# A change to a kernel

A Trainium2 kernel in Tile. Each change is traced through the code before it is run; then its result is given, and at the end why.

## The inputs

From the reference program:

~~~python
D_MODEL = 1024
BATCH = 1
SEQ = 1024
DEPTH = 1
D_MIX = D_MODEL
ATT_HEADS = 8
HEAD_DIM = 64
D_ATT = ATT_HEADS * HEAD_DIM
D_CONV = D_MIX - D_ATT
DILATED_PATTERNS = ((128, 1), (512, 4), (2048, 16))
ROPE_THETA = 500000.0
ROT_DIM = HEAD_DIM // 4
CONV_WIDTH = 31
N_MEM = 256
XATT_HEADS = 4
XATT_HEAD_DIM = D_MODEL // XATT_HEADS
D_FF = 4 * D_MODEL
D_IN = 3 * D_ATT + 2 * D_CONV
EPS = 1e-6
NEG_INF = -1e30
GRID_W = 64
N_ATT_HEADS = 8
ATT_HEAD_DIM = 64
D_ATT_2 = N_ATT_HEADS * ATT_HEAD_DIM
WIN_H_MAX = 8
WIN_W = 16
Q_BLOCK_W = 16
KV_BLOCK_W = Q_BLOCK_W + WIN_W
N_COL_BLOCKS = GRID_W // Q_BLOCK_W
D_REC = D_MODEL
N_REC_BLOCKS = 16
REC_BLOCK = D_REC // N_REC_BLOCKS
CONV_W = 4
LRU_C = 8.0
N_DIR = 2
D_FF_2 = 4 * D_MODEL
D_IN_2 = 3 * D_ATT_2 + 2 * D_REC + 2 * D_MODEL
SPLITS = [int(v) for v in np.cumsum([D_ATT_2, D_ATT_2, D_ATT_2, D_REC, D_REC, D_MODEL])]
_drawn_inputs = setup_inputs
def setup_inputs(seed=0):
    out = dict(first_inputs(seed))
    for name, value in second_inputs(seed + 1).items():
        if name != "x":
            out[name + "_2"] = value
    return out
def setup_inputs(seed=0):
    import zlib
    import numpy as np
    out = dict(_drawn_inputs(seed))
    spreads = {}
    factors = {'norm_mix_g': 4.801,
     'conv_ln_g': 3.589,
     'conv_ln_b': 3.203,
     'norm_x_g': 8.0,
     'norm_mem_g': 8.0,
     'norm_mlp_g': 7.876,
     'rpb_2': 56.895,
     'b_rg_a_2': 28.092,
     'b_rg_i_2': 8.0}
    for name, (base, spread) in spreads.items():
        noise = np.random.default_rng([zlib.crc32(name.encode()), seed]).standard_normal(out[name].shape)
        drawn = base * np.exp(spread * noise) if base else spread * noise
        out[name] = __import__('jax').numpy.asarray(drawn.astype(out[name].dtype))
    for name, factor in factors.items():
        out[name] = (out[name] * factor).astype(out[name].dtype)
    return out
~~~

## The kernel

This version passes the check below. Parts that the changes do not touch are left out, as marked.

~~~python
import math
from collections import deque
from contextlib import ExitStack
import concourse.bass as bass
import concourse.tile as tile
from concourse import mybir
from concourse.masks import make_identity
F32 = mybir.dt.float32
F32R = mybir.dt.float32r
I32 = mybir.dt.int32
BF16 = mybir.dt.bfloat16
AF = mybir.ActivationFunctionType
ALU = mybir.AluOpType
AX = mybir.AxisListType.X
PSUM = bass.MemoryType.PSUM
DRAM = bass.MemoryType.DRAM
P = 128
S = 1024
D = 1024
KT = D // P
NT = S // P
EPS = 1e-6
NEG = -1e30
NW = 12
def fp(ap):
    return ap.bitcast(F32)
class Builder:
    def __init__(self, tc, ctx, ins, out):
        self.tc, self.nc, self.i, self.out = tc, tc.nc, ins, out
        pool = lambda name, **kw: ctx.enter_context(tc.tile_pool(name=name, **kw))
        self.cpool = pool("const", bufs=1)
        self.sm = pool("sm", bufs=8)
        self.slots = pool("slots", bufs=1)
# ... lines 34 to 36 left out
        self.ps2 = pool("ps2", bufs=2, space=PSUM)
# ... lines 38 to 42 left out
        self.banks = 2
        self.added = {}
        self.bg = deque()
    def nm(self, s="t"):
        self.n += 1
        return f"{s}{self.n}"
    def layout(self, ff):
        self.stage.close()
        pool = lambda name, bufs: self.stage.enter_context(self.tc.tile_pool(name=name, bufs=bufs, reuse_waits="tile"))
        self.ff = ff
        if ff == "down":
            self.kpool = [pool("ffd0", 1)]
            self.keeps = [self.kpool[0].tile([P, 2, 512], F32, tag=f"k{q}", name=self.nm("keep")) for q in range(2)]
# ... lines 56 to 59 left out
            self.keeps += [self.kpool[1].tile([P, 2, 512], F32, tag=f"k{q}", name=self.nm("keep")) for q in range(2, 9)]
# ... lines 61 to 70 left out
    def pr(self, name="pr"):
        return (self.prpool if self.ff else self.wk).tile([P, 384], F32, tag="pr", name=self.nm(name), bufs=3)
    def slot(self, i, shape=(P, 1024), dt=F32, name="sl"):
        return self.slots.tile(list(shape), dt, tag=f"s{i}", name=self.nm(name))
    def mm(self):
        self.nmm += 1
        tag = ("mm", "pv", "sc")[self.nmm % self.banks] if self.wide else "mm"
        return self.ps2.tile([P, 512], F32, tag=tag, name=self.nm("mm"))
    def pv(self):
        return self.ps2.tile([P, 512], F32, tag="pv", name=self.nm("pv"))
    def sc(self):
        return self.ps2.tile([P, 512], F32, tag="sc", name=self.nm("sc"))
    def tp(self):
        return self.ps2.tile([P, 512], F32, tag="tp", name=self.nm("tp"))
    def t2k(self, shape=(P, 512), dt=F32):
        return self.wk.tile(list(shape), dt, tag="t2k", name=self.nm("t2k"), bufs=12 if self.ff else 4)
    def ev(self, shape=(P, 512), dt=F32):
        return self.wk.tile(list(shape), dt, tag="ev", name=self.nm("ev"), bufs=2)
    def small(self, n=1, tag="s1", bufs=None):
        return self.sm.tile([P, n], F32, tag=f"{tag}_{n}", name=self.nm("sm"), bufs=bufs or (4 if n < 8 else 2))
    def pump(self, us, after=None):
        with ExitStack() if after is None else self.tc.issue_after(after.ins):
            while self.bg and us > 0:
                cost, fn = self.bg.popleft()
                fn()
                us -= cost
    def drain(self):
        self.pump(1e9)
    def split(self, hi, lo, src, scale=None, eng=None):
        nc = self.nc
        if scale is None:
            nc.scalar.activation(hi, src, AF.Copy)
            (eng or nc.vector).tensor_tensor(out=lo, in0=src, in1=fp(hi), op=ALU.subtract)
        else:
            nc.scalar.activation(hi, src, AF.Copy, scale=scale)
            nc.vector.scalar_tensor_tensor(
                out=lo, in0=src, scalar=scale, in1=fp(hi), op0=ALU.mult, op1=ALU.subtract
            )
    def wtile(self, shape, dt=F32R, name="w"):
        return self.wpool.tile(list(shape), dt, tag="w", name=self.nm(name))
    def w_s(self, *parts):
        tiles = []
        for hf in range(2):
            raw = self.rpool.tile([P, 4, 256], F32, tag="raw", name=self.nm("raw"))
# ... lines 115 to 125 left out
        def get(k, c0, c1):
            hi, lo = tiles[k // 4]
            return hi[:, k % 4, c0:c1], lo[:, k % 4, c0:c1]
        return get
    def w_t(self, w):
        raw = self.rpool.tile([P, 1024], F32, tag="raw", name=self.nm("raw"))
        self.wq.dma_start(out=raw, in_=w)
        hi, lo = self.wtile([P, 1024]), self.wtile([P, 1024])
        self.split(hi, lo, raw)
        return hi, lo
    def mm3(self, ps, pairs):
        nc = self.nc
        n = len(pairs)
        for i, ((sh, sl), (mh, ml)) in enumerate(pairs):
            nc.tensor.matmul(ps, sh, mh, start=(i == 0), stop=False)
            nc.tensor.matmul(ps, sh, ml, start=False, stop=False)
            self.last = nc.tensor.matmul(ps, sl, mh, start=False, stop=(i == n - 1))
    def halves(self, *slots, nk=KT, name="x"):
        n = nk // 2
        res = []
        for s in slots:
            hi = [self.slot(s[q], (P, 2, 512), F32R, name + "h") for q in range(n)]
            lo = [self.slot(s[n + q], (P, 2, 512), F32R, name + "l") for q in range(n)]
            res.append([(hi[k // 2][:, k % 2, :], lo[k // 2][:, k % 2, :]) for k in range(nk)])
        return res
    def gemm_s(self, w, c0, xT, evac, js=(0, 1)):
# ... lines 152 to 165 left out
        with self.tc.high_priority(offset=400):
            for j in js:
                evac(j, pj[j])
    def tok(self, xT, t):
        o = (t % 4) * P
        return [tuple(a[:, o : o + P] for a in x) for x in xT[t // 4]]
    def down(self, h, ts, chunk, ws, tok0=0, scale=None):
        part = lambda c, t: c[:, t * P - tok0 : t * P - tok0 + P] if not isinstance(c, list) else c[t // 4][:, t % 4 * P : t % 4 * P + P]
        for t in ts:
# ... lines 175 to 190 left out
    def transposes(self, dst, srcs):
        for i, s in enumerate(srcs):
            self.nc.tensor.transpose(dst[:, i * P : (i + 1) * P], s, self.ident)
    def rsqrt(self, v, n=1):
        nc = self.nc
        r, t, hv = (self.small(8, f"rs{i}", bufs=4)[:, :n] for i in range(3))
        ts = lambda o, a, s1, s2, p0, p1: nc.vector.tensor_scalar(out=o, in0=a, scalar1=s1, scalar2=s2, op0=p0, op1=p1)
        tt = lambda o, a, q: nc.vector.tensor_tensor(out=o, in0=a, in1=q, op=ALU.mult)
        ts(t.bitcast(I32), v.bitcast(I32), 1, None, ALU.logical_shift_right, ALU.bypass)
        ts(r.bitcast(I32), t.bitcast(I32), -1.0, float(0x5F3759DF), ALU.mult, ALU.add)
        ts(hv, v, -0.5, None, ALU.mult, ALU.bypass)
        for _ in range(3):
            if n == 1:
                nc.vector.scalar_tensor_tensor(out=t, in0=hv, scalar=r, in1=r, op0=ALU.mult, op1=ALU.mult)
            else:
                tt(t, r, hv)
                tt(t, t, r)
            nc.vector.scalar_tensor_tensor(out=r, in0=t, scalar=1.5, in1=r, op0=ALU.add, op1=ALU.mult)
        return r
    def mean_sq(self, out, src, junks=None):
        nc = self.nc
        for t, x in enumerate(src):
            junk = junks[t] if junks else self.t2k((P, 1024), BF16)
            nc.scalar.activation(junk, x, AF.Square, accum_out=out[:, t : t + 1])
        nc.vector.tensor_scalar(out=out, in0=out, scalar1=1.0 / D, scalar2=EPS, op0=ALU.mult, op1=ALU.add)
    def rms(self, src, junks=None):
        ms = self.small(8, "ms", bufs=4)[:, : len(src)]
        self.mean_sq(ms, src, junks)
        return self.rsqrt(ms, len(src))
    def to_T(self, srcs, g0, g, xT, ahead=400):
        o = (g0 % 4) * P
        with self.tc.high_priority(offset=ahead):
            for k in range(KT):
                ps = self.sc() if k % 2 else self.tp()
                self.transposes(ps, [y[:, k * P : (k + 1) * P] for y in srcs])
                hi, lo = xT[g0 // 4][k]
                self.split(hi[:, o : o + 256], lo[:, o : o + 256], ps[:, :256], scale=g[:, k : k + 1])
    def norm_T(self, src, g, xT, n):
        nc = self.nc
        for t0 in range(0, len(src), n):
            xs = src[t0 : t0 + n]
            r = self.rms(xs)
            for t, x in enumerate(xs):
                nc.vector.tensor_scalar(out=x, in0=x, scalar1=r[:, t : t + 1], scalar2=None, op0=ALU.mult)
            for g0 in range(0, len(xs), 2):
                self.to_T(xs[g0 : g0 + 2], t0 + g0, g, xT)
    def raw_T(self, h, g, xT):
        for g0 in range(0, 4, 2):
            self.to_T(h[g0 : g0 + 2], g0, g, xT)
        def rest():
            for g0 in range(4, NT, 2):
                self.to_T(h[g0 : g0 + 2], g0, g, xT, 100)
        self.bg.append((0, rest))
        ms = self.small(NT, "rms8")
        self.mean_sq(ms, h)
        return ms
    def columns(self, name, rows, eng):
        nc = self.nc
        n = sum(r.shape[0] for r in rows)
        raw = self.pr("raw")[:, :P]
# ... lines 251 to 254 left out
        ps = self.tp()
        nc.tensor.transpose(ps[:, :n], raw[:n, :], self.ident[:n, :n])
        t = self.cpool.tile([P, n], F32, name=name)
# ... lines 258 to 263 left out
    def consts(self):
# ... lines 265 to 277 left out
        self.conv_w = c.tile([P, 124], F32, name="conv_wh")
        nc.vector.tensor_scalar(out=self.conv_w, in0=cw, scalar1=0.5, scalar2=None, op0=ALU.mult)
        self.clg_h = c.tile([P, 4], F32, name="clg_h")
        nc.vector.tensor_scalar(out=self.clg_h, in0=self.cln_g, scalar1=0.5, scalar2=None, op0=ALU.mult)
        self.clb_h = c.tile([P, 4], F32, name="clb_h")
        nc.vector.tensor_scalar(out=self.clb_h, in0=self.cln_b, scalar1=0.5, scalar2=None, op0=ALU.mult)
        self.rope = c.tile([P, 2, 8, 8], F32, name="rope")
        nc.gpsimd.dma_start(out=self.rope, in_=i["c_rope"])
def mem_norm(b):
    nc = b.nc
    raw = []
    for t in range(2):
        r = b.slot(29 + t, name="mem")
        nc.sync.dma_start(out=r, in_=b.i["mem"][0, t * P : (t + 1) * P, :])
        raw.append(r)
    tl = [b.slot(20 + n, (P, 4, 256), F32R, "memT") for n in range(4)]
    memT = [(tl[k // 4][:, k % 4, :], tl[2 + k // 4][:, k % 4, :]) for k in range(KT)]
    b.norm_T(raw, b.g_mem, [memT], 2)
    return memT
# ... lines 297 to 313 left out
def mix_part(b):
    nc, i = b.nc, b.i
    w_in = i["w_in"][0]
    b.xk_d = b.dram.tile([4, P, 2, 2, 256], F32, name="xk_d")
    b.xv_d = b.dram.tile([4, P, 2, 2, 256], F32, name="xv_d")
    b.wlo = nc.gpsimd
    xc = i["x"][0].rearrange("(l c) d -> c l d", c=4)
    raw = [b.slot(16 + t, name="x") for t in range(NT)]
# ... lines 322 to 329 left out
    xT = b.halves(range(0, 8), range(8, 16))
# ... lines 331 to 335 left out
        def first():
            acc[m] = b.slot(16 + m, name="acc")
            nc.scalar.activation(acc[m], u[m], AF.Identity, scale=w(15), bias=b.conv_b[:, m : m + 1])
        def tap(k):
            d = k - 15
            lo, hi = max(0, -d), S - max(0, d)
            nc.vector.scalar_tensor_tensor(
                out=acc[m][:, lo:hi], in0=u[m][:, lo + d : hi + d], scalar=w(k), in1=acc[m][:, lo:hi],
                op0=ALU.mult, op1=ALU.add,
            )
# ... lines 346 to 358 left out
                def ev_g(j, ps, m=m):
                    nc.scalar.activation(th[m][:, j * 512 : j * 512 + 512], ps, AF.Tanh, scale=0.5)
                def ev_a(j, ps, m=m):
                    o = u[m].rearrange("p (l c) -> p c l", c=4)[:, 2 * j : 2 * j + 2, :]
                    v3 = lambda a: a.rearrange("p (c l) -> p c l", c=2)
                    nc.vector.scalar_tensor_tensor(
                        out=o, in0=v3(th[m][:, j * 512 : j * 512 + 512]), scalar=1.0, in1=v3(ps),
                        op0=ALU.add, op1=ALU.mult,
                    )
# ... lines 368 to 375 left out
    b.v_d = b.dram.tile([S, 512], F32, name="v_d")
# ... lines 377 to 385 left out
    b.qk_d = b.dram.tile([4, 4, P, S], F32, name="qk_d")
# ... lines 387 to 409 left out
            def stage(p=p, half=half, y=y):
                sl = slice(half * 512, half * 512 + 512)
                for isk in range(2):
                    ps = b.tp()
                    b.transposes(ps, [y[:, t4, isk * P : isk * P + P] for t4 in range(4)])
                    hi, lo = b.t2k(dt=F32R), b.t2k(dt=F32R)
                    b.split(hi, lo, ps, scale=None if isk else 0.125)
                    for s, a in enumerate((hi, lo)):
                        nc.sync.dma_start(out=b.qk_d[p, 2 * isk + s, :, sl], in_=fp(a))
# ... lines 419 to 453 left out
    b.at_d = b.dram.tile([2, 2, 2, P, 2, 512], F32, name="at_d")
    last = []
    def result(p, j, put):
        if p < 3:
            hl = [b.t2k(dt=F32R) for _ in range(2)]
            put(*hl)
            for s in range(2):
                nc.sync.dma_start(out=b.at_d[s, j, p // 2, :, p % 2, :], in_=fp(hl[s]))
            return
        if not last:
            last.extend(b.slot(26 + s, (P, 2, 512), F32R, "att") for s in range(2))
        put(*(a[:, j, :] for a in last))
# ... lines 466 to 493 left out
def dilated_pair(b, p, masks, result):
# ... lines 495 to 498 left out
    def load_head(hh):
        f0, g0 = hh * 64, 64 - hh * 64
        qc[hh] = b.slot((13, 5)[hh], dt=F32R, name="qc")
        kz[hh] = b.wtile([P, 1024]) if hh else b.slot(4, dt=F32R, name="kz")
        kx[hh] = b.slot(6 + hh, dt=F32R, name="kx")
        for dst, own, other in ((qc[hh], 0, 1), (kz[hh], 2, 3), (kx[hh], 3, 2)):
            ld(dst[f0 : f0 + 64, :], own, f0, 64)
            ld(dst[g0 : g0 + 64, :], other, f0, 64)
# ... lines 507 to 516 left out
    O = [b.slot(26 + 2 * (p % 2) + kind, (P, 8, 2, 64), name="o") for kind in range(2)]
# ... lines 518 to 550 left out
        def values(pt, kb):
            if kb == 0 and t % 4 == 0:
                pvs[0] = b.pv().rearrange("p (u n) -> p u n", u=4)
            pv = pvs[0]
            nc.tensor.matmul(pv[:, t % 4, 0:96], pt[:, kb, :], vs[kb][:, vo : vo + 96], start=(kb == 0), stop=(kb == 1))
            if kb == 1 and t % 4 == 3:
                nc.scalar.copy(out=O[kind][:, t - 3 : t + 1, hh, :], in_=pv[:, :, f0 - vo : f0 - vo + 64])
        return scores, values
    attend(b, [unit(hh, kind, t) for hh in range(2) for kind in (1, 0) for t in range(8)], 2, lambda: b.pump(1.2))
    tt = lambda o, a, c, op: nc.vector.tensor_tensor(out=o, in0=a, in1=c, op=op)
    sB, e, wt, wc = (b.small(32, n, bufs=1) for n in ("sB", "un", "wt", "wc"))
    M = b.small(16, "unM", bufs=1)
# ... lines 563 to 586 left out
    for j in range(2):
        at = b.t2k()
        ps = b.tp()
# ... lines 590 to 593 left out
        ps = b.tp()
# ... lines 595 to 597 left out
        result(p, j, lambda hi, lo: b.split(v3(hi), v3(lo), at.rearrange("p (c l) -> p l c", c=4)))
def softmax_probs(b, sc, msk, nm, den, n):
    pr = b.pr("pr")[:, :n]
    b.nc.vector.tensor_tensor_reduce(
        out=sc, in0=sc, in1=msk, scale=-1.0, scalar=3e38, op0=ALU.add, op1=ALU.min, accum_out=nm
    )
    b.nc.scalar.activation(pr, sc, AF.Exp, scale=-1.0, bias=nm, accum_out=den)
    return pr
def transposed(b, pr, nb, on_act):
    tp = b.tp()
    for q in range(nb):
        b.nc.tensor.transpose(tp[:, q * P : q * P + P], pr[:, q * P : q * P + P], b.ident)
        yield
    pt = b.wk.tile([P, 3, P], F32, tag="pt", name=b.nm("pt"), bufs=3)[:, :nb, :]
    src = tp[:, : nb * P].rearrange("p (q n) -> p q n", q=nb)
    if on_act:
        b.nc.scalar.copy(out=pt, in_=src)
    else:
        b.nc.vector.tensor_copy(out=pt, in_=src)
    yield pt
# ... lines 618 to 635 left out
    b.banks = 2
    xT = b.halves(range(0, 8), range(8, 16))
    rr = b.rsqrt(b.raw_T(h, b.g_x, xT), NT)
    lru_consts(b)
    pend = None
# ... lines 641 to 648 left out
        def proj(j):
            xq[j] = tuple(b.slot(24 + (j * 2 + s), (P, 2, 512), F32R, "xq") for s in range(2))
            for m in range(2):
                b.gemm_s(
                    w, m * P, xT, lambda j_, ps: b.split(xq[j_][0][:, m, :], xq[j_][1][:, m, :], ps, scale=0.0625), js=(j,)
                )
                b.drain()
# ... lines 656 to 678 left out
        def values(pT):
            oh, ol = (b.slot(28 + s, (P, 2, 512), F32R, "xo") for s in range(2))
            for m in range(2):
                ps = b.mm()
                b.mm3(ps, [((xv[:, kb, 0, m * P : m * P + P], xv[:, kb, 1, m * P : m * P + P]), pT[kb]) for kb in range(2)])
                b.split(oh[:, m, :], ol[:, m, :], ps)
            return [(oh[:, m, :], ol[:, m, :]) for m in range(2)]
# ... lines 686 to 694 left out
        pend = (values(p1), wo)
    b.down(h, range(4, 8), *pend, tok0=512)
def ff_part(b, h, g, w_up, w_down, side=()):
    b.layout("up")
    hid = b.dram.tile([32, P, S], F32, name=b.nm("hid_d"))
    h_d = b.dram.tile([S, D], F32, name=b.nm("h_d"))
    ff_up(b, h, g, w_up, hid, h_d, side)
    b.layout("down")
    return ff_down(b, h_d, hid, w_down)
def ff_up(b, h, g, w_up, hid, h_d, side):
    nc = b.nc
    side = deque(side)
    tt = lambda o, x, y, op: nc.vector.tensor_tensor(out=o, in0=x, in1=y, op=op)
    def weights(c):
        raw = [b.rpool.tile([P, 4, 256], F32, tag="raw", name=b.nm("wr")) for _ in range(2)]
        for k in range(2):
            b.wq.dma_start(
                out=raw[k],
                in_=w_up[k * 512 : (k + 1) * 512, c * 256 : (c + 1) * 256].rearrange("(k p) n -> p k n", p=P),
            )
        blk = lambda f, k: raw[k][:, :, f * P : (f + 1) * P]
        L = {}
        def part(i, src):
            t = (b.wpool2 if i in (1, 2, 5) else b.wpool).tile([P, 2, 4, P], F32R, tag="w", name=b.nm("w"))
            b.split(t[:, 0], t[:, 1], src)
            L[i] = t[:, 0], t[:, 1]
        s1 = b.t2k((P, 4, P)) if c else b.slot(30, (P, 4, P), name="s")
        part(1, blk(0, 0))
        part(2, blk(0, 1))
        tt(s1, blk(1, 0), blk(1, 1), ALU.add)
        part(5, s1)
        tt(blk(1, 0), blk(0, 0), blk(1, 0), ALU.subtract)
        tt(s1, s1, blk(0, 0), ALU.subtract)
        part(6, s1)
        tt(blk(0, 1), blk(0, 1), s1, ALU.subtract)
        part(3, blk(0, 1))
        part(7, blk(1, 0))
        part(4, blk(1, 1))
        return L
    W = {0: weights(0)}
    r2at = (28, 29, 30, 20)
    tags = {1: range(0, 4), 2: range(4, 8), 3: range(8, 12), 5: range(12, 16), 6: range(24, 28), 7: range(16, 20), 4: r2at}
    X = {i: [None] * 4 for i in tags}
    def xpart(i, k, src):
        t = b.slot(tags[i][k], (P, 2, 512), F32R, "x")
        b.split(t[:, 0], t[:, 1], src)
        X[i][k] = t[:, 0], t[:, 1]
    def normed(t0):
        out = []
        for t in range(t0, t0 + 4):
            if t % 2 == 0:
                ys = [b.slot(12 + t + q, name="xn") for q in range(2)]
                r = b.rms(h[t : t + 2], ys)
            y = ys[t % 2]
            nc.vector.tensor_scalar(out=y, in0=h[t], scalar1=r[:, t % 2 : t % 2 + 1], scalar2=None, op0=ALU.mult)
            nc.gpsimd.dma_start(out=h_d[t * P : (t + 1) * P, :], in_=h[t])
            out.append(y)
        return out
    def turned(xn, k, at):
        r = b.slot(at, (P, 2, 512), name="r")
        for n in range(2):
            ps = (b.tp, b.sc)[n]()
            kk = k + 4 * n
            b.transposes(ps, [y[:, kk * P : (kk + 1) * P] for y in xn])
            nc.scalar.activation(r[:, n], ps, AF.Copy, scale=g[:, kk : kk + 1])
        return r[:, 0], r[:, 1]
    r1 = []
    with b.tc.high_priority(offset=400):
        xn = normed(0)
        for k in range(4):
            r1.append(turned(xn, k, 8 + k))
            xpart(1, k, r1[k][0])
            xpart(2, k, r1[k][1])
    def second():
        with b.tc.high_priority(offset=400):
            xn = normed(4)
            pairs = [b.slot(21 + q, (P, 2, 512), name="t") for q in range(2)]
            ts = [pairs[k // 2][:, k % 2] for k in range(4)]
            r2 = []
            for k in range(4):
                r2.append(turned(xn, k, r2at[k]))
                tt(ts[k], r2[k][0], r1[k][0], ALU.subtract)
                xpart(5, k, ts[k])
            for k in range(4):
                tt(ts[k], r2[k][1], ts[k], ALU.subtract)
                xpart(6, k, ts[k])
            for k in range(4):
                tt(ts[k], r1[k][1], ts[k], ALU.subtract)
            for k in range(4):
                xpart(3, k, r2[k][1])
            for k in range(4):
                tt(r2[k][0], r2[k][1], r2[k][0], ALU.subtract)
                xpart(7, k, r2[k][0])
            for k in range(4):
                xpart(4, k, ts[k])
    banks, sums = {}, {}
    def product(c, i):
        bank = {1: "a", 2: "a", 5: "b", 3: "b", 6: "c", 7: "c", 4: "c"}[i]
        opens = i in (1, 5, 6)
        if opens:
            banks[c, bank] = b.ps2.tile([P, 512], F32, tag={"a": "mm", "b": "pv", "c": "sc"}[bank], name=b.nm("ff"))
        ps = banks[c, bank]
        wh, wl = W[c][i]
        for k in range(4):
            xh, xl = X[i][k]
            for q, (l, r) in enumerate(((wh, xh), (wh, xl), (wl, xh))):
                b.last = nc.tensor.matmul(
                    ps, l[:, k, :], r, start=(opens and k == 0 and q == 0), stop=(k == 3 and q == 2), skip_group_check=True
                )
        with b.tc.high_priority(offset=400):
            if i == 1:
                sums[c, 1] = b.t2k()
                nc.scalar.copy(out=sums[c, 1], in_=ps)
                return
            if i in (5, 6):
                sums[c, i] = b.t2k()
                tt(sums[c, i], ps, sums[c, 1], ALU.add)
                return
            o = b.t2k()
            if i == 2:
                nc.scalar.activation(o, ps, AF.Relu)
                tt(o, o, o, ALU.mult)
            else:
                tt(o, ps, sums[c, {3: 6, 7: 5, 4: 1}[i]], ALU.add)
                nc.vector.scalar_tensor_tensor(out=o, in0=o, scalar=0.0, in1=o, op0=ALU.max, op1=ALU.mult)
            f, j = {2: (0, 0), 3: (0, 1), 7: (1, 1), 4: (1, 0)}[i]
            nc.gpsimd.dma_start(out=hid[2 * c + f, :, j * 512 : (j + 1) * 512], in_=o)
    W[1] = weights(1)
    second()
    order = [(c, i) for i in (1, 2, 5, 6, 3, 7) for c in (0, 1)] + [(0, 4)]
    for c in range(2, 15):
        order += [(c, 1), (c - 1, 4)] + [(c, i) for i in (5, 6, 2, 3, 7)]
    order += [(15, 1), (14, 4), (15, 2)] + [(15, i) for i in (5, 6, 3, 7, 4)]
    work = None
    for c, i in order:
        if i == 1 and 1 <= c < 15:
            W[c + 1] = W.get(c + 1) or weights(c + 1)
            work = side.popleft() if side else None
            if work:
                work[0]()
        product(c, i)
        if i == 6 and work:
            work[1]()
            work = None
def ff_down(b, h_d, hid, w_down):
    nc = b.nc
    C = 16
    tt = lambda o, x, y, op: nc.vector.tensor_tensor(out=o, in0=x, in1=y, op=op)
    lsrc = lambda i, k, c: hid[2 * c + k, :, i * 512 : (i + 1) * 512]
    rsrc = lambda k, n, c: w_down[(2 * c + k) * P : (2 * c + k + 1) * P, n * 512 : (n + 1) * 512]
    def kept(tile):
        ts = [tile(q) for q in range(C // 2)]
        return [ts[c // 2][:, c % 2, :] for c in range(C)]
    slot = lambda i: b.slot(i, (P, 2, 512), name="keep")
    A = kept(slot)
    B = kept(lambda q: slot(8 + q))
    Z = kept(lambda q: slot(24 + q) if q < 7 else b.keeps[8])
    Y = kept(lambda q: b.keeps[q])
    h = [b.slot(16 + t, name="h") for t in range(NT)]
    flow = {}
    state = {"dma": None}
    def dma(dst, src):
        with ExitStack() if state["dma"] is None else b.tc.issue_after(state["dma"].ins):
            state["dma"] = nc.sync.dma_start(out=dst, in_=src)
    def stream(key, src):
        flow[key] = b.xpool.tile([P, 512], F32, tag="x", name=b.nm("x"))
        dma(flow[key], src)
    def residual(c):
        if c % 2 == 0:
            t = c // 2
            dma(h[t], h_d[t * P : (t + 1) * P, :])
    sub, add = ALU.subtract, ALU.add
    prods = [
        dict(s1=[(0, lambda c: lsrc(0, 0, c))], keep=[(A, lambda c: rsrc(0, 0, c))], left=0, right=A,
             to=((0, 0), (0, 1), (1, 0), (1, 1))),
        dict(keep=[(B, lambda c: lsrc(1, 0, c)), (Z, lambda c: lsrc(1, 1, c)), (Y, lambda c: rsrc(0, 1, c))],
             sums=[(Z, B, Z, add), (A, Y, A, sub)], left=Z, right=A, to=((0, 1), (1, 1))),
        dict(s0=[(1, lambda c: lsrc(0, 0, c)), (2, lambda c: rsrc(1, 1, c))],
             sums=[(B, 1, B, sub), (Y, 2, Y, sub)], left=B, right=Y, to=((1, 0), (1, 1))),
        dict(s0=[(3, lambda c: lsrc(0, 0, c))], keep=[(B, lambda c: rsrc(1, 1, c))],
             sums=[(Z, Z, 3, sub), (A, B, A, sub)], left=Z, right=A, to=((0, 1), (1, 0), (1, 1))),
        dict(keep=[(Y, lambda c: lsrc(0, 1, c))], sums=[(Z, Y, Z, sub)], left=Z, right=B, to=((0, 1),)),
        dict(keep=[(Z, lambda c: rsrc(1, 0, c))], left=Y, right=Z, to=((0, 0),)),
        dict(s1=[(4, lambda c: lsrc(1, 1, c))], sums=[(A, Z, A, sub)], left=4, right=A, to=((1, 0),)),
    ]
    steps = [(p, c) for p in prods for c in range(C)]
    at = lambda x, c: x[c] if isinstance(x, list) else flow[x, c]
    parts = {}
    def loads(n, what):
        if n < len(steps):
            p, c = steps[n]
            for key, src in p.get(what, ()):
                if what == "keep":
                    dma(key[c], src(c))
                else:
                    stream((key, c), src(c))
    def sums(n):
        if n < len(steps):
            p, c = steps[n]
            for o, x, y, op in p.get("sums", ()):
                tt(at(o, c), at(x, c), at(y, c), op)
    def divide(n):
        if n < len(steps):
            p, c = steps[n]
            res = []
            for s, (x, pool) in enumerate(((p["left"], b.wpool), (p["right"], b.rpool))):
                if n >= len(steps) - LAST:
                    t = last_parts[2 * (len(steps) - 1 - n) + s]
                else:
                    t = pool.tile([P, 2, 512], F32R, tag="part", name=b.nm("part"))
                b.split(t[:, 0], t[:, 1], at(x, c))
                res.append((t[:, 0], t[:, 1]))
            parts[n] = res
    KEEP, FLOW, SUM, FLOW1, PART, LAST = 13, 11, 8, 5, 2, 3
    last_parts = []
    pend = deque()
    for n in range(-KEEP, len(steps)):
# ... lines 912 to 918 left out
        if n >= 0:
            for _ in range(-(-len(pend) // (C - n % C))):
                pend.popleft()()
        if 0 <= n + PART < len(steps) - LAST:
            divide(n + PART)
        if len(steps) - LAST <= n + LAST < len(steps):
            if not last_parts:
                last_parts += [b.slot(q, (P, 2, 512), F32R, "part") for q in (24, 25, 30)]
                last_parts += [
                    b.kpool[q > 1].tile([P, 2, 512], F32R, tag=f"k{q}", name=b.nm("part")) for q in (0, 1, 8)
# ... lines 929 to 933 left out
        if c == 0:
            ps = [
                b.ps2.tile([P, 512], F32, tag=(("mm", "tp"), ("sc", "pv"))[n // C % 2][q % 2], name=b.nm("fd")) for q in range(4)
            ]
        def products(n, q, c):
            (lh, ll), (rh, rl) = parts[n]
            sl = slice(q * P, (q + 1) * P)
            for x, (l, r) in enumerate(((lh, rh), (lh, rl), (ll, rh))):
                last = nc.tensor.matmul(ps[q], l[:, sl], r, start=(c == 0 and x == 0), stop=(c == C - 1 and x == 2))
            return last
        if n < len(steps) - LAST:
            with b.tc.issue_after(b.last.ins):
                for q in range(4):
                    last = products(n, q, c)
            b.last = last
        elif n == len(steps) - LAST:
            for q in range(4):
                with b.tc.issue_after(b.last.ins):
                    for m in range(n, len(steps)):
                        last = products(m, q, steps[m][1])
                b.last = last
        if c == C - 1:
            def evac(q, i, j, ps=ps):
                t = 4 * i + q
                hs = h[t][:, j * 512 : (j + 1) * 512]
                b.added[t] = tt(hs, hs, ps[q], add)
            pend += [lambda q=q, i=i, j=j, evac=evac: evac(q, i, j) for q in range(4) for i, j in p["to"]]
    with b.tc.high_priority(offset=400):
        while pend:
            pend.popleft()()
    return h
def ff_w(b, w_down, c):
    return [b.w_t(w_down[c * 256 + q * P : c * 256 + (q + 1) * P, :]) for q in range(2)]
def final_norm(b, h, g, out):
    nc = b.nc
    for t in range(NT):
        sq = b.small(2, "fsq")
        for n in range(2):
            junk = b.slot(8 + (2 * t + n) % 8, (P, 512), BF16, "junk")
            nc.scalar.activation(junk, h[t][:, n * 512 : n * 512 + 512], AF.Square, accum_out=sq[:, n : n + 1])
        ms = b.small(1, "fms")
        nc.vector.tensor_scalar(
            out=ms, in0=sq[:, 0:1], scalar1=sq[:, 1:2], scalar2=1.0 / D, op0=ALU.add, op1=ALU.mult
        )
        nc.vector.tensor_scalar(out=ms, in0=ms, scalar1=EPS, scalar2=None, op0=ALU.add)
        r = b.rsqrt(ms)
        for n in range(2):
            sl = slice(n * 512, n * 512 + 512)
            nc.vector.scalar_tensor_tensor(
                out=h[t][:, sl], in0=h[t][:, sl], scalar=r, in1=g[:, sl], op0=ALU.mult, op1=ALU.mult
            )
            (nc.sync, nc.scalar)[n].dma_start(out=out[0, t * P : (t + 1) * P, sl], in_=h[t][:, sl])
def bias_tables(b):
    nc, i = b.nc, b.i
    R1 = b.dram.tile([16, 8, 800], F32, name="rpb1_d")
    R2 = b.dram.tile([8, 16, 8, 544], F32, name="rpb2_d")
    b.bias_d = b.dram.tile([8, 3, P, 2, 384], F32, name="bias_d")
    rap = R2[:, :, :, :]
    pairs = [(n, half, 2 * q) for n in range(3) for half in range(2) for q in range(4)]
    state = {}
    def table():
        tab = b.slot(21, (8, 26, 32), name="tab")
        nc.gpsimd.memset(tab, 0.0)
        nc.gpsimd.dma_start(out=tab[:, 5:20, 0:31], in_=i["rpb_2"][0])
        for k in range(16):
            nc.gpsimd.dma_start(out=R1[k], in_=tab.rearrange("h r c -> h (r c)")[:, 15 - k : 815 - k])
        for r in range(8):
            nc.gpsimd.dma_start(out=R2[r], in_=R1[:, :, 32 * (7 - r) : 32 * (7 - r) + 544])
    def load(k):
        n, half, head = pairs[k]
        if head == 0:
            state["m", k // 4] = b.pr()
            nc.gpsimd.dma_start(out=state["m", k // 4], in_=i["c_maskN"][:, n, half])
        o = rap.offset + head * 544 + 32 - 8 * n + (128 if half else 0)
        state[k] = b.slot(22 + k % 2, (P, 2, 384), name="bt")
        nc.gpsimd.dma_start(out=state[k], in_=bass.AP(rap.tensor, o, [[8 * 544, P], [544, 2], [1, 384]]))
    def add(k):
        n, half, head = pairs[k]
        t, m = state.pop(k), state["m", k // 4]
        for x in range(2):
            nc.gpsimd.tensor_tensor(out=t[:, x], in0=t[:, x], in1=m, op=ALU.add)
            nc.gpsimd.dma_start(out=b.bias_d[head + x, n, :, half], in_=t[:, x])
    def step(k):
        for q in (2 * k - 2, 2 * k - 1):
            if 0 <= q < len(pairs):
                add(q)
    def ahead(k):
        for q in (2 * k, 2 * k + 1):
            if q < len(pairs):
                load(q)
    return [(lambda: None, table)] + [(lambda k=k: step(k), lambda k=k: ahead(k)) for k in range(13)]
def lru_consts(b):
# ... lines 1026 to 1031 left out
    b.conv_w2 = cw
    ts = lambda o, a, s1, s2, p0, p1: nc.vector.tensor_scalar(out=o, in0=a, scalar1=s1, scalar2=s2, op0=p0, op1=p1)
    tt = lambda o, a, q, op: nc.vector.tensor_tensor(out=o, in0=a, in1=q, op=op)
    b.ba_h = c.tile([P, 16], F32, name="ba_h")
    b.bi_h = c.tile([P, 16], F32, name="bi_h")
    ts(b.ba_h, ba, 0.5, None, ALU.mult, ALU.bypass)
    ts(b.bi_h, bi, 0.5, None, ALU.mult, ALU.bypass)
    b.bin_h = c.tile([P, 44], F32, name="bin_h")
    ts(b.bin_h, b.b_in, 0.5, None, ALU.mult, ALU.bypass)
    b.bin_q = c.tile([P, 4], F32, name="bin_q")
    ts(b.bin_q, b.b_in[:, 0:4], 0.125, None, ALU.mult, ALU.bypass)
    tmp = b.pr("sp")
    z, q, q2, acc = (tmp[:, 16 * n : 16 * n + 16] for n in range(4))
    ts(q, lam, -1.0, None, ALU.mult, ALU.bypass)
    tt(z, q, lam, ALU.min)
    nc.scalar.activation(z, z, AF.Exp)
    ts(acc, z, 2.0, None, ALU.add, ALU.bypass)
    nc.vector.reciprocal(out=acc, in_=acc)
    tt(z, z, acc, ALU.mult)
    tt(q2, z, z, ALU.mult)
    ts(acc, q2, 1.0 / 17, 1.0 / 15, ALU.mult, ALU.add)
    for n in (13, 11, 9, 7, 5, 3, 1):
        tt(acc, acc, q2, ALU.mult)
        ts(acc, acc, 1.0 / n, None, ALU.add, ALU.bypass)
    tt(acc, acc, z, ALU.mult)
    ts(q, q, 0.0, None, ALU.max, ALU.bypass)
    nc.vector.scalar_tensor_tensor(out=q, in0=acc, scalar=2.0, in1=q, op0=ALU.mult, op1=ALU.add)
    b.sp2 = c.tile([P, 16], F32, name="sp2")
    b.sp4n = c.tile([P, 16], F32, name="sp4n")
    ts(b.sp2, q, 2.0, None, ALU.mult, ALU.bypass)
    ts(b.sp4n, q, -4.0, None, ALU.mult, ALU.bypass)
def block2(b, h):
    nc, i = b.nc, b.i
    tt = lambda o, a, q, op: nc.vector.tensor_tensor(out=o, in0=a, in1=q, op=op)
    stt = lambda o, a, s, q, p0, p1: nc.vector.scalar_tensor_tensor(out=o, in0=a, scalar=s, in1=q, op0=p0, op1=p1)
    b.x1_d = b.dram.tile([S, D], F32, name="x1_d")
    gf = b.slot(11, name="gf")
    nc.sync.dma_start(out=gf, in_=i["norm_final_g"].partition_broadcast(P))
    xT = b.halves(range(0, 8))
    for g0 in range(0, NT, 2):
        ys = []
        for t in (g0, g0 + 1):
            y = b.slot(12 + t if t < 4 else 22 + t, name="xn")
            v, rr = (b.small(2, n) for n in ("bv", "br"))
            junk = b.t2k((P, 1024), BF16)
            nc.scalar.activation(junk, h[t], AF.Square, accum_out=v[:, 0:1])
            tt(h[t], h[t], gf, ALU.mult)
            junk = b.t2k((P, 1024), BF16)
            nc.scalar.activation(junk, h[t], AF.Square, accum_out=v[:, 1:2])
            nc.vector.tensor_scalar(out=v[:, 0:1], in0=v[:, 0:1], scalar1=1.0 / D, scalar2=EPS, op0=ALU.mult, op1=ALU.add)
            r1 = b.rsqrt(v[:, 0:1])
            tt(rr[:, 0:1], r1, r1, ALU.mult)
            tt(rr[:, 0:1], rr[:, 0:1], v[:, 1:2], ALU.mult)
            nc.vector.tensor_scalar(out=v[:, 1:2], in0=rr[:, 0:1], scalar1=1.0 / D, scalar2=EPS, op0=ALU.mult, op1=ALU.add)
            tt(rr[:, 1:2], b.rsqrt(v[:, 1:2]), r1, ALU.mult)
            nc.vector.tensor_scalar(out=y, in0=h[t], scalar1=rr[:, 1:2], scalar2=None, op0=ALU.mult)
            nc.scalar.activation(h[t], h[t], AF.Copy, scale=r1)
            nc.scalar.dma_start(out=b.x1_d[t * P : (t + 1) * P, :], in_=h[t])
            ys.append(y)
        if g0 < 4:
            b.to_T(ys, g0, b.g_ln1, xT)
        else:
            b.bg.append((0, lambda ys=ys, g0=g0: b.to_T(ys, g0, b.g_ln1, xT, 100)))
    xT += b.halves(range(8, 16))
    b.wlo = nc.gpsimd
    w_in = i["w_in_2"][0]
    b.v2_d = b.dram.tile([S, 512], F32, name="v2_d")
    b.qk2_d = b.dram.tile([4, 4, P, S], F32, name="qk2_d")
    b.th_d = b.dram.tile([16, P, S], F32, name="th_d")
    b.rec_d = b.dram.tile([2, 4, P, 2, 512], F32, name="rec_d")
    b.na_d = b.dram.tile([2, 2, 2, P, 2, 512], F32, name="na_d")
    b.pa_d = b.dram.tile([8, P, S], F32, name="pa_d")
    def v_chunk(n):
        w = b.w_s(w_in[:, 1024 + n * 256 : 1024 + n * 256 + 256])
        bv = b.pr("bv")[:, :256]
        nc.gpsimd.dma_start(out=bv, in_=i["b_in_2"][0, 1024 + n * 256 : 1024 + n * 256 + 256].partition_broadcast(P))
        for t in range(NT):
            ps = b.mm()
            b.mm3(ps[:, :256], [(x, w(k, 0, 256)) for k, x in enumerate(b.tok(xT, t))])
            st = b.pr("st")[:, :256]
            with b.tc.high_priority(offset=400):
                tt(st, ps[:, :256], bv, ALU.add)
            nc.sync.dma_start(out=b.v2_d[t * P : (t + 1) * P, n * 256 : n * 256 + 256], in_=st)
    def qk_chunk(p):
        w = b.w_s(w_in[:, p * P : p * P + P], w_in[:, 512 + p * P : 512 + p * P + P])
        for isk in range(2):
            def ev(j, ps, isk=isk):
                y, hi, lo = b.t2k(), b.t2k(dt=F32R), b.t2k(dt=F32R)
                if isk:
                    nc.scalar.activation(y, ps, AF.Identity, bias=b.b_in[:, 4 + p : 5 + p])
                else:
                    nc.scalar.activation(
                        y.rearrange("p (n r c) -> p r n c", n=4, r=8), ps.rearrange("p (r n c) -> p r n c", r=8, n=4),
                        AF.Identity, bias=b.bin_q[:, p : p + 1], scale=0.125,
                    )
                b.split(hi, lo, y)
                for s, a in enumerate((hi, lo)):
                    nc.sync.dma_start(out=b.qk2_d[p, 2 * isk + s, :, j * 512 : j * 512 + 512], in_=fp(a))
            b.gemm_s(w, isk * P, xT, ev)
    def gate_chunk(q):
        w = b.w_s(w_in[:, 3584 + q * 256 : 3584 + q * 256 + 256])
        for mm in range(2):
            m = 2 * q + mm
            def ev(j, ps, m=m):
                th = b.ev()
                nc.scalar.activation(th, ps, AF.Tanh, scale=0.5, bias=b.bin_h[:, 28 + m : 29 + m])
                nc.scalar.dma_start(out=b.th_d[m, :, j * 512 : j * 512 + 512], in_=th)
            b.gemm_s(w, mm * P, xT, ev)
    GC = math.sqrt(2.0 / math.pi)
    gy, u, done = {}, {}, set()
    def until(step):
        while step not in done:
            b.bg.popleft()[1]()
# ... lines 1145 to 1154 left out
            def ev(j, ps, m=m):
                y, y2 = b.t2k(), b.t2k()
                o = gy[m][:, j * 512 : j * 512 + 512]
                bias = b.b_in[:, 20 + m : 21 + m]
                nc.scalar.activation(y, ps, AF.Identity, bias=bias)
                nc.scalar.activation(y2, ps, AF.Square, bias=bias)
                nc.vector.tensor_scalar(out=y2, in0=y2, scalar1=0.044715, scalar2=1.0, op0=ALU.mult, op1=ALU.add)
                tt(y2, y2, y, ALU.mult)
                nc.scalar.activation(y2, y2, AF.Tanh, scale=GC)
                stt(o, y2, 1.0, y, ALU.add, ALU.mult)
# ... lines 1165 to 1174 left out
            def ev(j, ps, m=m):
                nc.scalar.activation(u[m][:, j * 512 : j * 512 + 512], ps, AF.Identity, bias=b.b_in[:, 12 + m : 13 + m])
# ... lines 1177 to 1179 left out
    def lru_ops(m):
        st = {}
        def conv():
# ... lines 1183 to 1191 left out
            raw = b.rpool.tile([P, 4, P], F32, tag="raw", name=b.nm("raw"))
# ... lines 1193 to 1215 left out
        def chain(dr):
            A, C = st["A"][dr], st["C"][dr]
            B = b.slot((28, 30)[dr], name="lruB")
            E = b.slot(29, name="lruE")
# ... lines 1220 to 1239 left out
        def rec():
            A = st["A"]
            tt(A[0], A[0], A[1], ALU.add)
            for j in range(2):
                sl = slice(j * 512, j * 512 + 512)
                r = b.t2k()
                stt(r, A[0][:, sl], 0.5, gy[m][:, sl], ALU.mult, ALU.mult)
                nc.sync.dma_start(out=b.rec_d[j, m // 2, :, m % 2, :], in_=r)
            done.add(("rec", m))
# ... lines 1249 to 1253 left out
    b.banks = 3
# ... lines 1255 to 1274 left out
    b.banks = 2
# ... lines 1276 to 1281 left out
def nbhd_part(b):
    nc, i = b.nc, b.i
    tt = lambda o, a, q, op: nc.vector.tensor_tensor(out=o, in0=a, in1=q, op=op)
# ... lines 1285 to 1287 left out
    for p in range(4):
        V = [b.slot(22 + q, (P, 2, 4, P), name="nV") for q in range(2)]
# ... lines 1290 to 1293 left out
        O = b.slot(30, (P, 8, 2, 64), name="nO")
# ... lines 1295 to 1316 left out
            def scores():
                if n == 0:
                    pvs["den", hh, half] = b.small(4, "nden")
                sc = b.sc()
                nc.tensor.matmul(sc[:, :384], qs[:, qt], keys(kz), start=True, stop=False)
                nc.tensor.matmul(sc[:, :384], qs[:, qt], keys(kx), start=False, stop=True)
                bt = bias[(0, 1, 1, 2)[n]][:, 1 - half, :]
                return softmax_probs(b, sc[:, :384], bt, b.small(1, "nnm"), pvs["den", hh, half][:, n : n + 1], 384)
# ... lines 1325 to 1352 left out
def load_halves(b, s0, s1, nk, src, name):
    n = nk // 2
    res = []
    for j, s in enumerate((s0, s1)):
        ts = [[b.slot(s[a * n + q], (P, 2, 512), F32R, name) for q in range(n)] for a in range(2)]
        for q in range(n):
            for a in range(2):
                b.nc.sync.dma_start(out=fp(ts[a][q]), in_=src[a, j, q])
        res.append([(ts[0][k // 2][:, k % 2, :], ts[1][k // 2][:, k % 2, :]) for k in range(nk)])
    return res
def natt_part(b):
    nc, i = b.nc, b.i
    att = load_halves(b, (24, 25, 26, 27), (28, 29, 22, 23), 4, b.na_d, "na")
    for q in range(4):
        raw = b.rpool.tile([P, 4, 256], F32, tag="raw", name=b.nm("raw"))
# ... lines 1368 to 1373 left out
            def ev(j, ps, m=m):
                th = (b.ev, b.t2k)[j]()
                sl = slice(j * 512, j * 512 + 512)
                nc.sync.dma_start(out=th, in_=b.th_d[m, :, sl])
                nc.vector.scalar_tensor_tensor(out=th, in0=th, scalar=1.0, in1=ps, op0=ALU.add, op1=ALU.mult)
                nc.sync.dma_start(out=b.pa_d[m, :, sl], in_=th)
            b.gemm_s(w, mm * P, att, ev)
def merge_part(b):
    nc, i = b.nc, b.i
    rec = b.halves(range(0, 8), range(8, 16), name="rec")
    for j in range(2):
        for q in range(4):
            raw = b.rpool.tile([P, 2, 512], F32, tag="raw", name=b.nm("raw"))
# ... lines 1387 to 1400 left out
            def ev(j, ps, m=m, mh=mh, ml=ml):
                th, pa = b.t2k(), b.t2k()
                sl = slice(j * 512, j * 512 + 512)
                nc.sync.dma_start(out=th, in_=b.th_d[8 + m, :, sl])
                nc.sync.dma_start(out=pa, in_=b.pa_d[m, :, sl])
                nc.vector.scalar_tensor_tensor(out=th, in0=th, scalar=1.0, in1=ps, op0=ALU.add, op1=ALU.mult)
                nc.vector.tensor_tensor(out=pa, in0=pa, in1=th, op=ALU.add)
                b.split(mh[:, sl], ml[:, sl], pa, scale=0.5)
# ... lines 1409 to 1420 left out
def build(tc, ins, out, stop=None):
    with ExitStack() as ctx:
        b = Builder(tc, ctx, ins, out)
        b.ident = b.cpool.tile([P, P], F32, name="ident")
# ... lines 1425 to 1478 left out
_INS = [
# ... lines 1480 to 1484 left out
def kernel(**inputs):
# ... lines 1486 to 1492 left out
    for n, a in data.items():
        a = np.ascontiguousarray(a)
        arrays[f"in_{n}_dram"] = a
        args[n] = nc.dram_tensor(f"in_{n}_dram", a.shape, mybir.dt.from_np(a.dtype), kind="ExternalInput").ap()
    out = nc.dram_tensor("out_0_dram", (1, S, D), F32, kind="ExternalOutput").ap()
# ... lines 1498 to 1502 left out
~~~

## The check

Each version is built for the chip and then run in the instruction-level simulator with its race detector on. The run must end, and the outputs must be finite and agree with the reference within bounds. A version can fail by a data race, a semaphore race, a deadlock, NaN or inf, wrong values, a read of memory that it has not written, or a refusal by the build. The simulator fills memory that was never written with NaN and refuses most reads of bytes that still belong to an earlier tile. Tile gives a tile its slot at its first write; tiles of one tag take their slots in the order in which the code first writes them, while other ready work may be reordered; a deadlock over slots is found when the kernel is built.

## Change 1, to the kernel above

~~~diff
--- before.py
+++ after.py
@@ -769,25 +769,31 @@
         with b.tc.high_priority(offset=400):
             xn = normed(4)
             pairs = [b.slot(21 + q, (P, 2, 512), name="t") for q in range(2)]
-            ts = [pairs[k // 2][:, k % 2] for k in range(4)]
-            r2 = []
+            t1 = [pairs[k // 2][:, k % 2] for k in range(4)]
+            t23 = []
             for k in range(4):
-                r2.append(turned(xn, k, r2at[k]))
-                tt(ts[k], r2[k][0], r1[k][0], ALU.subtract)
-                xpart(5, k, ts[k])
+                gs = [g[:, k + 4 * n : k + 4 * n + 1] for n in range(2)]
+                ps = b.tp(), b.sc()
+                for n in range(2):
+                    b.transposes(ps[n], [y[:, (k + 4 * n) * P : (k + 4 * n + 1) * P] for y in xn])
+                t23.append(b.slot(r2at[k], (P, 2, 512), name="t"))
+                t2 = t23[k][:, 0]
+                nc.vector.scalar_tensor_tensor(out=t1[k], in0=ps[0], scalar=gs[0], in1=r1[k][0], op0=ALU.mult, op1=ALU.subtract)
+                nc.vector.scalar_tensor_tensor(out=t2, in0=ps[1], scalar=gs[1], in1=t1[k], op0=ALU.mult, op1=ALU.subtract)
+                nc.scalar.activation(t23[k][:, 1], ps[1], AF.Copy, scale=gs[1])
+                xpart(5, k, t1[k])
             for k in range(4):
-                tt(ts[k], r2[k][1], ts[k], ALU.subtract)
-                xpart(6, k, ts[k])
+                xpart(6, k, t23[k][:, 0])
             for k in range(4):
-                tt(ts[k], r1[k][1], ts[k], ALU.subtract)
+                tt(t1[k], t23[k][:, 0], r1[k][0], ALU.subtract)
+                xpart(7, k, t1[k])
             for k in range(4):
-                xpart(3, k, r2[k][1])
+                tt(t1[k], r1[k][1], t23[k][:, 0], ALU.subtract)
             for k in range(4):
-                tt(r2[k][0], r2[k][1], r2[k][0], ALU.subtract)
-                xpart(7, k, r2[k][0])
+                xpart(3, k, t23[k][:, 1])
             for k in range(4):
-                xpart(4, k, ts[k])
-    banks, sums = {}, {}
+                xpart(4, k, t1[k])
+    banks, sums, stored = {}, {}, []
     def product(c, i):
         bank = {1: "a", 2: "a", 5: "b", 3: "b", 6: "c", 7: "c", 4: "c"}[i]
         opens = i in (1, 5, 6)
@@ -818,24 +824,25 @@
                 tt(o, ps, sums[c, {3: 6, 7: 5, 4: 1}[i]], ALU.add)
                 nc.vector.scalar_tensor_tensor(out=o, in0=o, scalar=0.0, in1=o, op0=ALU.max, op1=ALU.mult)
             f, j = {2: (0, 0), 3: (0, 1), 7: (1, 1), 4: (1, 0)}[i]
-            nc.gpsimd.dma_start(out=hid[2 * c + f, :, j * 512 : (j + 1) * 512], in_=o)
+            stored.append(nc.gpsimd.dma_start(out=hid[2 * c + f, :, j * 512 : (j + 1) * 512], in_=o))
     W[1] = weights(1)
-    second()
-    order = [(c, i) for i in (1, 2, 5, 6, 3, 7) for c in (0, 1)] + [(0, 4)]
+    order = [(c, i) for i in (1, 2, 5, 6, 7, 3) for c in (0, 1)] + [(0, 4)]
     for c in range(2, 15):
         order += [(c, 1), (c - 1, 4)] + [(c, i) for i in (5, 6, 2, 3, 7)]
     order += [(15, 1), (14, 4), (15, 2)] + [(15, i) for i in (5, 6, 3, 7, 4)]
     work = None
-    for c, i in order:
+    for n, (c, i) in enumerate(order):
+        if n == 4:
+            second()
         if i == 1 and 1 <= c < 15:
             W[c + 1] = W.get(c + 1) or weights(c + 1)
             work = side.popleft() if side else None
-            if work:
-                work[0]()
         product(c, i)
-        if i == 6 and work:
-            work[1]()
-            work = None
+        if work and i in (4, 3):
+            with b.tc.issue_after(stored[-1].ins):
+                work[i == 3]()
+            if i == 3:
+                work = None
 def ff_down(b, h_d, hid, w_down):
     nc = b.nc
     C = 16
@@ -958,15 +965,19 @@
                 hs = h[t][:, j * 512 : (j + 1) * 512]
                 b.added[t] = tt(hs, hs, ps[q], add)
             pend += [lambda q=q, i=i, j=j, evac=evac: evac(q, i, j) for q in range(4) for i, j in p["to"]]
-    with b.tc.high_priority(offset=400):
-        while pend:
-            pend.popleft()()
+    b.late = {4 + q: add for q, add in enumerate(pend)}
     return h
+def finish(b, t, after):
+    if t in b.late:
+        with b.tc.high_priority(offset=400), b.tc.issue_after(after.ins):
+            b.late.pop(t)()
 def ff_w(b, w_down, c):
     return [b.w_t(w_down[c * 256 + q * P : c * 256 + (q + 1) * P, :]) for q in range(2)]
 def final_norm(b, h, g, out):
     nc = b.nc
+    last = None
     for t in range(NT):
+        finish(b, t, last)
         sq = b.small(2, "fsq")
         for n in range(2):
             junk = b.slot(8 + (2 * t + n) % 8, (P, 512), BF16, "junk")
@@ -979,7 +990,7 @@
         r = b.rsqrt(ms)
         for n in range(2):
             sl = slice(n * 512, n * 512 + 512)
-            nc.vector.scalar_tensor_tensor(
+            last = nc.vector.scalar_tensor_tensor(
                 out=h[t][:, sl], in0=h[t][:, sl], scalar=r, in1=g[:, sl], op0=ALU.mult, op1=ALU.mult
             )
             (nc.sync, nc.scalar)[n].dma_start(out=out[0, t * P : (t + 1) * P, sl], in_=h[t][:, sl])
@@ -1068,30 +1079,37 @@
     gf = b.slot(11, name="gf")
     nc.sync.dma_start(out=gf, in_=i["norm_final_g"].partition_broadcast(P))
     xT = b.halves(range(0, 8))
-    for g0 in range(0, NT, 2):
+    last = None
+    for g0 in range(0, NT, 4):
         ys = []
-        for t in (g0, g0 + 1):
+        v, rr = (b.small(8, n) for n in ("bv", "br"))
+        for q in range(4):
+            t = g0 + q
+            finish(b, t, last)
+            junk = b.t2k((P, 1024), BF16)
+            nc.scalar.activation(junk, h[t], AF.Square, accum_out=v[:, q : q + 1])
+            last = tt(h[t], h[t], gf, ALU.mult)
+            junk = b.t2k((P, 1024), BF16)
+            nc.scalar.activation(junk, h[t], AF.Square, accum_out=v[:, 4 + q : 5 + q])
+        v0, v1, rr = v[:, 0:4], v[:, 4:8], rr[:, 0:4]
+        nc.vector.tensor_scalar(out=v0, in0=v0, scalar1=1.0 / D, scalar2=EPS, op0=ALU.mult, op1=ALU.add)
+        r1 = b.rsqrt(v0, 4)
+        tt(rr, r1, r1, ALU.mult)
+        tt(rr, rr, v1, ALU.mult)
+        nc.vector.tensor_scalar(out=v1, in0=rr, scalar1=1.0 / D, scalar2=EPS, op0=ALU.mult, op1=ALU.add)
+        tt(rr, b.rsqrt(v1, 4), r1, ALU.mult)
+        for q in range(4):
+            t = g0 + q
             y = b.slot(12 + t if t < 4 else 22 + t, name="xn")
-            v, rr = (b.small(2, n) for n in ("bv", "br"))
-            junk = b.t2k((P, 1024), BF16)
-            nc.scalar.activation(junk, h[t], AF.Square, accum_out=v[:, 0:1])
-            tt(h[t], h[t], gf, ALU.mult)
-            junk = b.t2k((P, 1024), BF16)
-            nc.scalar.activation(junk, h[t], AF.Square, accum_out=v[:, 1:2])
-            nc.vector.tensor_scalar(out=v[:, 0:1], in0=v[:, 0:1], scalar1=1.0 / D, scalar2=EPS, op0=ALU.mult, op1=ALU.add)
-            r1 = b.rsqrt(v[:, 0:1])
-            tt(rr[:, 0:1], r1, r1, ALU.mult)
-            tt(rr[:, 0:1], rr[:, 0:1], v[:, 1:2], ALU.mult)
-            nc.vector.tensor_scalar(out=v[:, 1:2], in0=rr[:, 0:1], scalar1=1.0 / D, scalar2=EPS, op0=ALU.mult, op1=ALU.add)
-            tt(rr[:, 1:2], b.rsqrt(v[:, 1:2]), r1, ALU.mult)
-            nc.vector.tensor_scalar(out=y, in0=h[t], scalar1=rr[:, 1:2], scalar2=None, op0=ALU.mult)
-            nc.scalar.activation(h[t], h[t], AF.Copy, scale=r1)
+            last = nc.vector.tensor_scalar(out=y, in0=h[t], scalar1=rr[:, q : q + 1], scalar2=None, op0=ALU.mult)
+            nc.scalar.activation(h[t], h[t], AF.Copy, scale=r1[:, q : q + 1])
             nc.scalar.dma_start(out=b.x1_d[t * P : (t + 1) * P, :], in_=h[t])
             ys.append(y)
-        if g0 < 4:
-            b.to_T(ys, g0, b.g_ln1, xT)
-        else:
-            b.bg.append((0, lambda ys=ys, g0=g0: b.to_T(ys, g0, b.g_ln1, xT, 100)))
+        for g in (g0, g0 + 2):
+            if g < 4:
+                b.to_T(ys[g : g + 2], g, b.g_ln1, xT)
+            else:
+                b.bg.append((0, lambda ys=ys[g - 4 : g - 2], g=g: b.to_T(ys, g, b.g_ln1, xT, 100)))
     xT += b.halves(range(8, 16))
     b.wlo = nc.gpsimd
     w_in = i["w_in_2"][0]
~~~

### Trace

1. The diff, in order.
   - `second()`: drops `turned`. It evacuates `tp`/`sc` banks straight into t1 (slots 21, 22) and t23 (slots 28, 29, 30, 20), and X[7] now comes before X[3].
   - `product`: the `hid` stores are collected in `stored`.
   - Order list: 7 before 3 for c = 0, 1. `second()` is called at n == 4. Side work hangs on i == 4 and i == 3, under `issue_after`.
   - `ff_down`: the last four adds go to `b.late`. `finish` runs them.
   - `final_norm`: calls `finish` and keeps `last`.
   - `block2`: groups of four tokens, tiles `bv_8`/`br_8`, `rsqrt(.., 4)`, and `to_T` called per pair.

2. Algebra of `second()`. Write a = r1[k][0], b' = r1[k][1], c0 = g·ps[0], c1 = g·ps[1].
   - The old code gave X5 = c0−a, X6 = c1−X5, X4 = b'−X6, X3 = c1, X7 = c1−c0.
   - The new code gives t1 = c0−a and t2 = c1−t1.
   - X7 = t2−a = c1−c0+a−a = c1−c0, the same up to fp32 rounding.
   - Then `tt(t1[k], r1[k][1], t23[k][:, 0])` gives b'−t2, which is X4. X3 reads t23[k][:, 1] = c1. All five match.

3. Slot lifetimes there.
   - xn of `normed(4)` sits in slots 16 to 19, and X[7] takes 16 to 19. All transposes of xn are in the first loop, so they are traced before any `xpart(7, …)`.
   - r1 sits in 8 to 11, as does X[3]. The last r1 reads are the `r1[k][1]` subtractions, and `xpart(3…)` follows them.
   - X[4] reuses 28, 29, 30, 20. For k=0 it first writes after `xpart(3, 0, t23[0][:, 1])`, and for k=3 after the last t23 read. The sources of X[4] are slots 21 and 22, so no source is overwritten.

4. Operand legality. `scalar_tensor_tensor` has one PSUM tensor, one SBUF tensor and a [P,1] scalar; the Trainium skill's PSUM page forbids only two tensor inputs from PSUM. VectorE and ScalarE both read ps[1], where that page makes simultaneous access a collision. Both are accesses to one tile, which Tile orders per bank.

5. Could `second()` at n == 4 leave a tag in a bad order?
   - Before it now come weights(2) (at n=1) and products (0,1), (1,1), (0,2), (1,2).
   - Those use mm banks, t2k, raw and w tiles. `second()` uses tp, sc, numbered slots and small tiles, and no t2k, since `rms` is given `ys` as junk.
   - The sc tag is opened by `product` only at i = 6, after n = 4. So each tag keeps its former first-write order.
   - X[1] and X[2] are written before the loop, and X[5] before product (0,5). If weights(2) waits on W[0] part 6, `second()` does not wait on that part, and it can be scheduled.

6. Is 7 before 3 sound for c = 0, 1? Bank "b" holds P5 then P5+P3. Bank "c" holds P6, P6+P7, P6+P7+P4. Product 7 reads sums[c,5] and product 3 reads sums[c,6], both made by n = 7. The `start` flags stay on 1, 5 and 6. The wpool count is in left-out `layout`; W[1] part 7 could be late only if that pool held fewer than six tiles, which cannot be read here.

7. Side work, run by hand.
   - n=1 pops (None, table). At (0,3) i==3 selects work[1], so table runs and work becomes None. (1,3) and (0,4) do nothing.
   - c=2: pop (step 0, ahead 0). (1,4) runs step(0), and (2,3) runs ahead(0), loading 0 and 1.
   - c=3: (2,4) runs step(1), adding 0 and 1; (3,3) loads 2 and 3.
   - c=14: step(12) adds 22 and 23. Fourteen entries meet c = 1..14, so nothing remains.
   - Each call follows a product of kind 4 or 3, which appended to `stored`, so `stored[-1]` exists. The edge points back to an earlier GpSimd instruction. Table's slot 21 is last read by `xpart(4…)`, traced earlier.

8. Which adds are in `b.late`? At n%16 = 15 the divisor is 1, so older entries are all popped first. Then product 6, with `to=((1, 0),)`, appends four, q = 0..3, t = 4+q. The keys 4 to 7 match. The comprehension's `add` is local to it, so `evac` still sees `ALU.add`. Each `evac` binds its own `ps`.

9. Do the late adds block anything?
   - For n//16 = 6 the tags are mm, tp, mm, tp, so ps[1] and ps[3] hold both tp slots until the adds for t = 5 and t = 7.
   - In `block2` the group 0 `to_T` takes `self.tp()` for even k, and it is traced before those adds. Is this a cycle?
   - The t=4 add is ordered after `last`, the y operation of t = 3. The t=5 add follows `tt(h[4], h[4], gf)`. These need h, gf, t2k junk, bv/br and rs tiles.
   - None of them needs a `to_T` output: y for t<4 is in 12 to 15, and `to_T` writes slots 0 to 7 from it. The group 1 Square junks wait only on earlier Squares.
   - So the adds are ready without the transposes, and Tile may schedule them ahead. The chain is y(3) → add 4 → h4·gf → add 5 → tp free → `to_T`, which is acyclic. It costs time only.

10. Who reads h[4..7] before `finish`? In `block2` each t calls `finish(b, t, last)` before the first Square of h[t]; `final_norm` does the same. At t = 0..3 no key matches, so `last = None` is never dereferenced. `build` is left out, and any reader of h or of `b.added` between the calls cannot be seen.

11. The `block2` arithmetic.
    - v[:, 0:4] holds Σh², v[:, 4:8] holds Σ(h·gf)², and every column is written before use.
    - r1 = rsqrt(v0/D+eps); rr = r1²·v1; v1 = rr/D+eps; rr = rsqrt(v1)·r1. This is the former chain, four wide.
    - `rsqrt(…, 4)` takes the n≠1 branch: t = r·hv, then t·r, the same value. r1 outlives one further `rsqrt`, and the rs tags have 4 buffers. bv_8 and br_8 have 2 buffers for two groups.

12. Transposes in `block2`. For g = 0, 2, `ys[g:g+2]`. For g0 = 4 the lambdas bind ys[0:2] with g = 4 and ys[2:4] with g = 6. xT[1] exists by then, since `xT += …` extends the same list. The second half uses slots 8 to 15, where gf (11) and xn (12 to 15) have all their readers traced before.

13. Weighing. No printed line shows a fault. The riskiest new access is the late read of the mm/tp banks after later tp tiles are requested. It is closed by the fact that `finish(b, t, last)` depends only on vector work free of `to_T`, while Tile holds the tp slots until those reads. Smaller risks are the unseen `build` and the wpool size. The forecast is a pass.

Verdict before the run: it passes the check (chance of passing: 83 in 100).

### Result

The version passed the check. It also gave the right result on a Trainium2 chip.

## Why change 1 passed

A near version deadlocked:

~~~text
DeadlockException: Deadlock detected!
Tile keep2136_11237 (needed by I-11268, InstDMACopy from kernel.py::865) is waiting for a slot of tag 's0' of pool 'slots' (bufs=1); all of that tag's slots are held by x1723_8592.
Tile x1808_8941 (needed by I-8942, InstActivation from kernel.py::102) is waiting for a slot of tag 's28' of pool 'slots' (bufs=1); all of that tag's slots are held by t1782_8839.
Tile x1809_8944 (needed by I-8945, InstActivation from kernel.py::102) is waiting for a slot of tag 's29' of pool 'slots' (bufs=1); all of that tag's slots are held by t1786_8856.
[cut]
~~~

From that version to this one:

~~~diff
--- before.py
+++ after.py
@@ -787,11 +787,11 @@
             for k in range(4):
                 tt(t1[k], t23[k][:, 0], r1[k][0], ALU.subtract)
-                tt(t23[k][:, 0], r1[k][1], t23[k][:, 0], ALU.subtract)
+                xpart(7, k, t1[k])
+            for k in range(4):
+                tt(t1[k], r1[k][1], t23[k][:, 0], ALU.subtract)
             for k in range(4):
                 xpart(3, k, t23[k][:, 1])
             for k in range(4):
-                xpart(7, k, t1[k])
-            for k in range(4):
-                xpart(4, k, t23[k][:, 0])
+                xpart(4, k, t1[k])
     banks, sums, stored = {}, {}, []
     def product(c, i):
@@ -827,5 +827,5 @@
             stored.append(nc.gpsimd.dma_start(out=hid[2 * c + f, :, j * 512 : (j + 1) * 512], in_=o))
     W[1] = weights(1)
-    order = [(c, i) for i in (1, 2, 5, 6, 3, 7) for c in (0, 1)] + [(0, 4)]
+    order = [(c, i) for i in (1, 2, 5, 6, 7, 3) for c in (0, 1)] + [(0, 4)]
     for c in range(2, 15):
         order += [(c, 1), (c - 1, 4)] + [(c, i) for i in (5, 6, 2, 3, 7)]
~~~

The easiest place to break is where `xpart(4, k, …)` takes its slots. It asks for `tags[4]`, which is `r2at = (28, 29, 30, 20)`. Those are the slots where `t23.append(b.slot(r2at[k], (P, 2, 512), name="t"))` put the t23 tiles. The pool has `bufs=1`, so X[4] gets its slot only when that t23 tile is released. Its first write is the activation in `b.split(t[:, 0], t[:, 1], src)`, which also reads `src`.

This version keeps `src` elsewhere: `tt(t1[k], r1[k][1], t23[k][:, 0], ALU.subtract)` puts X4's value in t1, in slots 21 and 22. The last t23 reader is then `xpart(3, k, t23[k][:, 1])`, which comes before `xpart(4, k, t1[k])`. Moving `xpart(7, k, t1[k])` up frees t1 for this reuse.

The near version wrote the value into `t23[k][:, 0]` and called `xpart(4, k, t23[k][:, 0])`. The first write of the new tile needed the old tile's slot and also read the old tile. The message shows this for s28 (x1808 behind t1782) and s29 (x1809 behind t1786). The s0 line, keep2136 behind x1723, is likely a consequence: the products stall, so X[1] is never released.

The slot rule comes from the stated check and the message; the self-wait comes from the code.

The trace in hindsight. Step 3 decided it: "The sources of X[4] are slots 21 and 22", with the last t23 read before X[4]. That is the property the near version lacked, although the step framed it as overwriting rather than as a wait for a slot, and step 13 ranked the late bank reads as riskier. The recount of the order list, the side work, the late keys 4 to 7 and the tp banks agrees with the code. Steps 6 and 10 left open the size of `wpool` (in `layout`) and the readers of h in `build`; the pass shows that neither breaks this version, in the simulator or, by the separate chip run, in the chip's result. The acyclic chain of step 9 also held.

To carry over. When an edit moves a value into scratch that shares a `bufs=1` tag with a later tile, check that the later tile's first write does not read its source from the very tile whose slot it needs.
